# A change to a kernel

A Trainium2 kernel in raw Bass. Each change is traced through the code before it is run; then its result is given, and at the end why.

## The inputs

From the reference program:

~~~python
D_MODEL = 1024
BATCH = 1
SEQ = 512
DEPTH = 2
D_FF = 2816
LN_EPS = 1e-5
RMS_EPS = 1e-6
DEEPNORM_ALPHA = (2 * DEPTH) ** 0.25
DEEPNORM_BETA = (8 * DEPTH) ** -0.25
HALF_STEP = 0.5
N_EVEN = (DEPTH + 1) // 2
N_ODD = DEPTH // 2
NEG = -1e30
BIG = 1e9
ALIBI_MAX_BIAS = 8.0
MLA_HEADS = 8
MLA_Q_RANK = 384
MLA_KV_RANK = 256
MLA_NOPE = 64
MLA_ROPE = 32
MLA_V = 64
ROPE_THETA = 10000.0
MLA_BLOCK = 128
NSA_HEADS = 8
NSA_KV_GROUPS = 2
NSA_HEADS_PER_GROUP = NSA_HEADS // NSA_KV_GROUPS
NSA_HEAD_DIM = 64
CMP_LEN = 32
CMP_STRIDE = 16
CMP_HIDDEN = 256
SEL_BLOCK = 64
SEL_TOPK = 16
WIN = 512
NSA_CHUNK = SEL_BLOCK
DIL_PATTERNS = ((128, 1), (512, 4), (2048, 16))
DIL_GROUPS = 3
DIL_HEADS_PER_GROUP = 4
DIL_HEAD_DIM = 128
DIL_CHUNK = 128
DIL_MAX_WIN = 2048
NSA_KV_WIDTH = NSA_KV_GROUPS * NSA_HEAD_DIM
EVEN_SPLITS = (MLA_Q_RANK, MLA_KV_RANK, MLA_ROPE, NSA_HEADS * NSA_HEAD_DIM) + (NSA_KV_WIDTH,) * 6 + (3 * NSA_HEADS,)
EVEN_IN = sum(EVEN_SPLITS)
~~~

The reference program's inputs, by name, type and shape:

~~~text
x: float32 [1, 512, 1024]
positions: int32 [1, 512]
ln1_g: float32 [2, 1024]
ln1_b: float32 [2, 1024]
ffn1_w_gate: float32 [2, 1024, 2816]
ffn1_w_up: float32 [2, 1024, 2816]
ffn1_w_down: float32 [2, 2816, 1024]
mix_in_even: float32 [1, 1024, 1976]
mla_q_norm: float32 [1, 384]
mla_kv_norm: float32 [1, 256]
mla_w_uq: float32 [1, 384, 768]
mla_w_uk: float32 [1, 256, 512]
mla_w_uv: float32 [1, 256, 512]
nsa_cmp_pos: float32 [1, 32, 64]
nsa_cmp_k_w1: float32 [1, 2048, 256]
nsa_cmp_k_w2: float32 [1, 256, 64]
nsa_cmp_v_w1: float32 [1, 2048, 256]
nsa_cmp_v_w2: float32 [1, 256, 64]
mix_out_even: float32 [1, 1024, 1024]
mix_in_odd: float32 [1, 1024, 4608]
mix_out_odd: float32 [1, 512, 1024]
ln2_g: float32 [2, 1024]
ln2_b: float32 [2, 1024]
ffn2_w_gate: float32 [2, 1024, 2816]
ffn2_w_up: float32 [2, 1024, 2816]
ffn2_w_down: float32 [2, 2816, 1024]
ln3_g: float32 [2, 1024]
ln3_b: float32 [2, 1024]
~~~

## The kernel

This version passes the check below. Parts that the changes do not touch are left out, as marked.

~~~python
from contextlib import ExitStack
import numpy as np
import concourse.bass as bass
from concourse import mybir
F32 = mybir.dt.float32
F32R = mybir.dt.float32r
I32 = mybir.dt.int32
ACT = mybir.ActivationFunctionType
ALU = mybir.AluOpType
AX = mybir.AxisListType
P = 128
D_MODEL, SEQ, DEPTH, D_FF = 1024, 512, 2, 2816
KD = D_MODEL // P
KF = D_FF // P
TT = SEQ // P
ALPHA = (2 * DEPTH) ** 0.25
LN_EPS, RMS_EPS = 1e-5, 1e-6
BIG = 1e30
H = 8
Q_RANK, KV_RANK, NOPE, ROPE = 384, 256, 64, 32
KQ, KV = Q_RANK // P, KV_RANK // P
MLA_SCALE = (NOPE + ROPE) ** -0.5
DH = 64
NSA_SCALE = DH ** -0.5
NC = SEQ // 16 - 1
# ... lines 26 to 28 left out
DG, DHEADS = 3, 4
# ... lines 30 to 32 left out
C_INVD, C_RMS_EPS, C_FREQ, C_TURN, C_PHASE = range(5)
# ... lines 34 to 36 left out
PI2_C = float(2 * np.pi - PI2_A - PI2_B)
PI_SAFE = float(np.nextafter(np.float32(np.pi), np.float32(0)))
class Store:
    pass
RAW, SPLIT = 4, 2
UNIT = KD * P
LEAD = SPLIT
# ... lines 44 to 50 stand in the diff
VG = 2 * 2 * DH + 24
# ... lines 52 to 58 stand in the diff
U_EVEN = len(FFN_W)
U_ODD = 3 * len(FFN_W) + EVEN_UNITS
N_UNITS = len(WIDTH)
LN_OF_FFN = (0, 2, 3, 5)
GU_STEPS = KF // 2
DN_STEPS = 2
DN_UNITS = 12
def load_unit(sp, t, u, src, width, d=0):
    sp.wait_ge(t.units_split, d + (u + 1))
    sp.dma_start(t.raw[:, u % RAW, :width], src).then_inc(t.raw_landed[u % RAW], 16)
def split_hi(act, t, u, d=0):
    if u >= N_UNITS:
        return
    act.wait_ge(t.raw_landed[u % RAW], d * (16 // RAW) + 16 * (u // RAW + 1))
    act.wait_ge(t.units_used, d + (u + 1))
    act.activation(t.whi[:, u % SPLIT, :WIDTH[u]], t.raw[:, u % RAW, :WIDTH[u]],
                   ACT.Copy).then_inc(t.units_hi, 1)
def split_lo(dve, t, u, d=0):
    if u >= N_UNITS:
        return
    dve.wait_ge(t.units_hi, d + (u + 1))
    dve.tensor_tensor(t.wlo[:, u % SPLIT, :WIDTH[u]], t.raw[:, u % RAW, :WIDTH[u]],
                      t.whi[:, u % SPLIT, :WIDTH[u]].bitcast(F32), ALU.subtract
                      ).then_inc(t.units_split, 1)
def split_ready(pe, t, u, d=0):
    pe.wait_ge(t.units_split, d + (RAW + u + 1))
def used(eng, t, u, d=0):
    eng.wait_ge(t.units_used, d + (SPLIT + u + 1))
def product3(pe, out, wh, wl, xh, xl, start, stop):
    pe.matmul(out, wl, xh, start=start, stop=False)
    pe.matmul(out, wh, xl, start=False, stop=False)
    return pe.matmul(out, wh, xh, start=False, stop=stop)
def ffn_sync(sp, t, f):
# ... lines 92 to 97 left out
    with sp.Fori(0, DN_STEPS) as i:
        for j in range(DN_UNITS):
            m, part = divmod(j, 3)
            row = t.w_down[f][bass.ds(4 * i + m, 1)].rearrange("a p n -> p (a n)")
            at, w = DN_STARTS[part] * P, DN_BLOCKS[part] * P
            load_unit(sp, t, u0 + 2 * KF + j, row[:, at:at + w], w, DN_UNITS * i)
def first_pair(pe, t, u0, banks, x_ready):
    split_ready(pe, t, u0 + 1)
    for k in range(KD):
        pe.wait_ge(x_ready, k + 1)
        b = slice(k * P, k * P + P)
        for j in range(2):
# ... lines 110 to 112 left out
            if k == KD - 1:
                last.then_inc(t.units_used, 1)
def ffn_tensor(pe, t, f, x_ready):
    u0, ln = U_FFN[f], LN_OF_FFN[f]
    pe.sem_inc(t.h_mul[f], 2)
    pe.sem_inc(t.z_done[ln], 2)
    def gate_up(j, i):
# ... lines 120 to 127 left out
        last.then_inc(t.units_used, 1)
# ... lines 129 to 135 left out
    with pe.Fori(0, DN_STEPS) as i:
        for j in range(DN_UNITS):
            m, part = divmod(j, 3)
            split_ready(pe, t, u1 + j, DN_UNITS * i)
            if part == 0:
                pe.wait_ge(t.z_done[ln], 4 * i + (m + 1))
# ... lines 142 to 149 left out
            last.then_inc(t.units_used, 1)
# ... lines 151 to 226 left out
def norm_tensor(pe, t, ln):
# ... lines 228 to 237 left out
    pe.wait_ge(t.z_done[ln], KD + 2)
# ... lines 239 to 241 left out
    for n, (b, src) in enumerate(((7, t.zsum), (6, t.sq))):
        pe.wait_ge(t.diag, TT * 2 * ln + TT * (n + 1))
        pe.matmul(t.bank[b][:, :], t.ones[:, :], src[:, :], start=True, stop=True).then_inc(t.maps, 1)
def norm_scalar(act, t, ln):
# ... lines 246 to 248 left out
    act.wait_ge(t.z_done[ln], KD + 2)
    act.activation(t.sq[:, :], t.xt[:, KD - 1, :], ACT.Square).then_inc(t.last_sq, 1)
# ... lines 251 to 253 left out
    for k in range(KD) if ln < 5 else ():
        act.wait_ge(t.norm_b, KD * ln + k + 1)
        act.activation(t.xh[:, k, :], t.norm_tmp[k % 2][:, :], ACT.Identity,
                       bias=t.gains[:, 2 * which + 1, layer, k:k + 1],
                       scale=t.gains[:, 2 * which, layer, k:k + 1]).then_inc(t.x_hi[ln], 1)
def norm_vector(dve, t, ln):
# ... lines 260 to 265 left out
    dve.tensor_tensor(t.stats[:, :], t.part_stats[:, :], t.bank[7][:, 0:8], ALU.add).then_inc(c, 1)
    dve.wait_ge(c, 6 * ln + 2)
    dve.tensor_tensor(t.mu2[:, :], t.stats[:, 0:4], t.stats[:, 0:4], ALU.mult).then_inc(c, 1)
# ... lines 269 to 272 left out
    dve.reciprocal(t.rstd[:, :], t.std[:, :]).then_inc(c, 1)
    dve.wait_ge(c, 6 * ln + 5)
    for i in range(TT):
        dve.tensor_scalar(t.zsum[:, i * P:i * P + P], t.ident[:, :], t.rstd[:, i:i + 1], None,
                          ALU.mult).then_inc(t.diag, 1)
    dve.scalar_tensor_tensor(t.nmr[:, :], t.stats[:, 0:4], -1.0, t.rstd[:, :], ALU.mult,
                             ALU.mult).then_inc(c, 1)
    dve.wait_ge(c, 6 * ln + 6)
    for i in range(TT):
        dve.tensor_scalar(t.sq[:, i * P:i * P + P], t.ident[:, :], t.nmr[:, i:i + 1], None,
                          ALU.mult).then_inc(t.diag, 1)
    which, layer = ln % 3, ln // 3
    for k in range(KD + 2):
        if k < KD:
            dve.wait_ge(t.maps, 2 * ln + 1)
            dve.tensor_tensor(t.xt[:, k, :], t.xt[:, k, :], t.bank[7][:, :], ALU.mult).then_inc(t.norm_a, 1)
        if 1 <= k <= KD:
# ... lines 290 to 296 left out
            dve.tensor_tensor(t.norm_tmp[n % 2][:, :], t.xt[:, n, :], t.bank[6][:, :],
                              ALU.add).then_inc(t.norm_b, 1)
        if k >= 2:
            n = k - 2
            dve.wait_ge(t.norm_b, KD * ln + n + 1)
            dve.tensor_scalar(t.xt[:, n, :], t.norm_tmp[n % 2][:, :], t.gains[:, 2 * which, layer, n:n + 1],
                              t.gains[:, 2 * which + 1, layer, n:n + 1], ALU.mult,
                              ALU.add).then_inc(t.norm_c, 1)
# ... lines 305 to 310 left out
def out_proj_tile(pe, t, ln, m, wh, wl, oh, ol, tiles, o_ready):
    pe.wait_ge(t.z_done[ln], m + 1)
    pe.wait_ge(o_ready[0], o_ready[1])
    for k in range(tiles):
        b = slice(k * P, k * P + P)
        last = product3(pe, t.bank[4 + m % 2][:, :], wh[:, b], wl[:, b], oh[:, k, :], ol[:, k, :],
                        k == 0, k == tiles - 1)
    return last
def mixer_residual(dve, t, ln, m):
    dve.scalar_tensor_tensor(t.xt[:, m, :], t.xt[:, m, :], ALPHA, t.bank[4 + m % 2][:, :],
                             ALU.mult, ALU.add).then_inc(t.z_done[ln], 1)
T_BANKS = 2
PT_SLOTS = 4
def plan_items(raw_items):
    fill = chunk = 0
    items = []
    for n, it in enumerate(raw_items):
        runs, col = [], 0
        for q, k, d, coef, width in it["runs"]:
            at = 0
            while at < width:
                w = min(width - at, 512 - col % 512)
                runs.append((fill + col // 512, col % 512, col, w, q, k[:, at:at + w], d[:, at:at + w], coef))
                at, col = at + w, col + w
        fills = range(fill, fill + -(-col // 512))
        fill = fills[-1] + 1
        chunks, c0 = [], 0
        for b in range(0, len(it["blocks"]), 4):
            part = it["blocks"][b:b + 4]
            cols, here = c0, []
            for w, v in part:
                here.append((cols, w, v))
                cols += w
            chunks.append((chunk, b, here))
            chunk, c0 = chunk + 1, cols
        item = Store()
# ... lines 347 to 352 stand in the diff
    for f in it.fills:
        if f >= len(a.score):
            pe.wait_ge(a.scores_read, f - len(a.score) + 1)
        runs = [r for r in it.runs if r[0] == f]
        for _, bc, _, w, q, k, _, _ in runs:
            last = pe.matmul(a.score[f % len(a.score)][:, bc:bc + w], q, k, start=True, stop=True)
        last.then_inc(a.scores_ready, 1)
def turn_tensor(pe, a, it, c):
    chunk, _, blocks = it.chunks[c]
    pe.wait_ge(a.probs_ready, it.n + 1)
    if chunk >= T_BANKS:
        pe.wait_ge(a.pt_ready, chunk - T_BANKS + 1)
    for j, (col, w, _) in enumerate(blocks):
        last = pe.transpose(a.turn[chunk % T_BANKS][0:w, j * P:j * P + P],
                            a.s[:, it.n % a.slots, col:col + w], a.ident[:, :])
    last.then_inc(a.turned, 1)
def values_tensor(pe, a, it, c):
# ... lines 370 to 376 stand in the diff
                         a.pt[0:w, chunk % PT_SLOTS, j * P:j * P + P],
                         start=it.first and b0 + j == 0, stop=it.last and b0 + j == it.n_blocks - 1)
    last.then_inc(a.values_done, 1)
def attention_tensor(pe, a, items):
    for it in items[:a.lead]:
        scores_tensor(pe, a, it)
    behind = []
    for it in items:
        if it.n + a.lead < len(items):
            scores_tensor(pe, a, items[it.n + a.lead])
        for c in range(len(it.chunks)):
            turn_tensor(pe, a, it, c)
            behind.append((it, c))
            if len(behind) > 2:
# ... lines 391 to 470 stand in the diff
        s = a.s[:, it.n % a.slots, 0:it.width]
        g.wait_ge(a.inv_ready, 2 * (it.n + 1))
        g.tensor_scalar(s, s, a.inv[:, c], 1.0, ALU.mult, ALU.mult).then_inc(a.probs_ready, 1)
KPE, XCMP, KSW, QN, VSW, HCMP, UK, KC, VC, UV, UQ = 5, 6, 10, 12, 16, 20, 24, 28, 29, 30, 34
RMS_AFTER = 8
def emptied(n):
    return n + 1 if n < HCMP else n + 1 - (UK - HCMP)
def even_sync(sp, t):
    e = t.even
    for u in range(EVEN_UNITS):
        if u < VSW:
            src = t.ev_in[u]
        elif u < 19:
            src = t.ev_vg[:, VG_TILES[u - VSW][0] * VG:VG_TILES[u - VSW][1] * VG]
        elif u < 27:
            src = t.ev_w1[u - 19]
        elif u < 29:
            src = (t.ev_uk, t.ev_uv)[u - 27]
        elif u < 33:
            src = t.ev_uq[u - 29]
        else:
            src = t.ev_out[u - 33]
# ... lines 493 to 498 left out
def even_tensor(pe, t, x_ready):
    e = t.even
    def tile(n):
        if HCMP <= n - 4 < UK:
            pe.wait_ge(e.gelu, n - 3 - HCMP)
        elif n >= 4:
            pe.wait_ge(e.evac, emptied(n - 4))
        return t.bank[n % 4]
    def unit(u):
        split_ready(pe, t, U_EVEN + u)
        s = (U_EVEN + u) % SPLIT
        return t.whi[:, s, :], t.wlo[:, s, :]
    first_pair(pe, t, U_EVEN, t.bank[0:2], x_ready)
    for u in range(2, EVEN_IN_UNITS):
# ... lines 513 to 527 left out
        last.then_inc(t.units_used, 1)
# ... lines 529 to 534 left out
    for kind in range(2):
        for m in range(2):
            bank = tile(HCMP + 2 * kind + m)
            for half in range(2):
# ... lines 539 to 545 left out
                last.then_inc(t.units_used, 1)
    wh, wl = unit(27)
    for m in range(4):
        bank = tile(UK + m)
# ... lines 550 to 554 left out
        last.then_inc(e.tile_done if m < 3 else t.units_used, 1)
    bank = tile(KC)
    pe.wait_ge(e.gelu, 4)
    for m in range(2):
        last = pe.matmul(bank[:, 0:NB], t.w2k[:, m, :], e.gel[:, 0, m, :], start=m == 0, stop=m == 1)
    last.then_inc(e.tile_done, 1)
    bank = tile(VC)
# ... lines 562 to 565 left out
    last.then_inc(e.tile_done, 1)
    wh, wl = unit(28)
    for i in range(TT):
        bank = tile(UV + i)
# ... lines 570 to 573 left out
        last.then_inc(e.tile_done if i < TT - 1 else t.units_used, 1)
    for v in range(UQ_UNITS):
        wh, wl = unit(29 + v)
        for hh in range(2):
# ... lines 578 to 583 left out
            last.then_inc(t.units_used if hh else e.tile_done, 1)
    pe.wait_ge(e.evac, emptied(UQ + H - 1))
    pe.wait_ge(e.k_rot, H)
    attention_tensor(pe, e, e.items)
    pe.sem_inc(t.z_done[1], 2)
    for m in range(KD):
        wh, wl = unit(33 + m)
        out_proj_tile(pe, t, 1, m, wh, wl, t.xh, t.xl, KD, (e.o_ready, KD)).then_inc(t.units_used, 1)
def even_vector(dve, t):
    e = t.even
    def rope(bank, tab, out):
        dve.tensor_tensor(e.ra[64:96, :], bank[64:96, :], tab[64:96, :], ALU.mult).then_inc(e.rope, 1)
        dve.tensor_tensor(e.rb[64:96, :], bank[96:128, :], tab[96:128, :], ALU.mult).then_inc(e.rope, 1)
# ... lines 597 to 599 left out
    def empty(n, last):
        last.then_inc(e.evac, 1)
    for u in range(EVEN_UNITS - KD):
        split_lo(dve, t, U_EVEN + u + LEAD)
        if u < EVEN_IN_UNITS:
# ... lines 605 to 618 left out
            if u < VSW:
                last.then_inc(e.evac, 1)
            for i in range(TT) if u == EVEN_IN_UNITS - 1 else ():
                dve.tensor_copy(e.vn[:, :, i, :], t.bank[i][:, 0:2 * P].rearrange("p (a n) -> p a n", a=2))
                dve.tensor_copy(e.gate[:, i * 24:i * 24 + 24], t.bank[i][:, 2 * P:VG]).then_inc(e.evac, 1)
            if u in (RMS_AFTER + 1, RMS_AFTER + 2):
                r = u - RMS_AFTER - 1
                dve.wait_ge(e.rms_std, r + 1)
                dve.reciprocal(e.rs[:, r, :], e.rs[:, r, :]).then_inc(e.rms_inv, 1)
            if u == RMS_AFTER + 4:
                dve.wait_ge(e.rms_inv, 2)
                for x in range(KV + KQ):
                    dve.scalar_tensor_tensor(e.craw[:, x, :], e.craw[:, x, :], t.rms_g[:, x:x + 1],
                                             e.rs[:, 0 if x < KV else 1, :], ALU.mult,
                                             ALU.mult).then_inc(e.c_full, 1)
# ... lines 634 to 643 left out
        elif u == 27:
            dve.wait_ge(e.gate_exp, 1)
            dve.tensor_scalar(e.gate[:, :], e.gate[:, :], 1.0, None, ALU.add).then_inc(e.gate_step, 1)
            dve.wait_ge(e.gate_step, 1)
            dve.reciprocal(e.gate[:, :], e.gate[:, :]).then_inc(e.gate_step, 1)
            dve.wait_ge(e.gate_step, 2)
            dve.tensor_scalar(e.gate[:, 0:H], e.gate[:, 0:H], t.cmp_valid[:, 0:1], None,
                              ALU.mult).then_inc(e.gate_step, 1)
            for m in range(4):
                if m < 3:
                    dve.wait_ge(e.tile_done, m + 1)
# ... lines 655 to 657 left out
                dve.tensor_copy(e.kt[0:64, 2 * m + 1, :], t.bank[(UK + m) % 4][64:128, :]).then_inc(e.evac, 1)
            dve.wait_ge(e.tile_done, 4)
            dve.tensor_copy(e.kc[:, :], t.bank[KC % 4][:, 0:NB]).then_inc(e.evac, 1)
            dve.wait_ge(e.tile_done, 5)
            dve.tensor_copy(e.vc[0:NC, :], t.bank[VC % 4][0:NC, 0:2 * DH]).then_inc(e.evac, 1)
        elif u == 28:
            for i in range(TT):
                if i < TT - 1:
                    dve.wait_ge(e.tile_done, 6 + i)
                else:
                    used(dve, t, U_EVEN + u)
                dve.tensor_copy(e.vm[:, i, :], t.bank[(UV + i) % 4][:, :]).then_inc(e.evac, 1)
        elif u >= 29:
            for h in (2 * (u - 29), 2 * (u - 29) + 1):
                bank = t.bank[(UQ + h) % 4]
                if h % 2:
                    used(dve, t, U_EVEN + u)
                else:
                    dve.wait_ge(e.tile_done, 9 + h // 2)
                dve.tensor_scalar(e.qt[0:64, h, :], bank[0:64, :], MLA_SCALE, None, ALU.mult)
                dve.wait_ge(e.evac, emptied(UQ + h - 1))
                rope(bank, t.rope_q, e.qt[64:96, h, :]).then_inc(e.evac, 1)
# ... lines 680 to 686 stand in the diff
        mixer_residual(dve, t, 1, m)
def even_scalar(act, t):
    e = t.even
    for u in range(EVEN_UNITS - KD):
        split_hi(act, t, U_EVEN + u + LEAD)
        if 1 <= u <= KV + KQ:
            x = u - 1
            act.wait_ge(e.evac, x + 1)
# ... lines 695 to 697 left out
        if u == RMS_AFTER:
            for r in range(2):
                act.wait_ge(e.rms_sum, (KV, KV + KQ)[r])
                act.activation(e.rs[:, r, :], t.bank[4 + r][:, :], ACT.Sqrt,
                               bias=t.cst[:, C_RMS_EPS:C_RMS_EPS + 1]).then_inc(e.rms_std, 1)
        if u == RMS_AFTER + 5:
            for x in range(KV + KQ):
                act.wait_ge(e.c_full, x + 1)
                act.activation(e.ch[:, x, :], e.craw[:, x, :], ACT.Copy).then_inc(e.c_hi, 1)
        if u == 16:
            for kind in range(2):
                act.wait_ge(e.b_full, kind + 1)
                act.activation(e.bh[:, kind, :, :], e.bf[:, kind, :, :], ACT.Copy).then_inc(e.b_hi, 1)
        if u in (20, 22, 24, 26):
            m = (u - 20) // 2
            used(act, t, U_EVEN + u)
            act.activation(e.gel[:, m // 2, m % 2, :], t.bank[(HCMP + m) % 4][:, 0:NB],
                           ACT.Gelu_apprx_tanh).then_inc(e.gelu, 1)
# ... lines 716 to 722 stand in the diff
    for i in range(TT):
        w = width(i)
        if t.n_dist:
            g.wait_ge(t.dist_step, t.n_dist)
        t.n_dist += 1
        g.tensor_scalar(t.dist[:, 0:w], keys(i), t.neg_pos_q[:, i:i + 1], -1.0, ALU.add,
                        ALU.mult).then_inc(t.dist_step, 1)
        g.wait_ge(t.dist_step, t.n_dist)
        g.wait_ge(*mask_ready)
        t.n_dist += 1
        g.tensor_tensor(out[:, i, 0:w], out[:, i, 0:w], t.dist[:, 0:w], ALU.add
                        ).then_inc(t.dist_step, 1)
def even_gpsimd(g, t):
    e = t.even
    for kind in range(2):
        g.wait_ge(e.evac, XCMP + 2 * kind + 2)
        for m in range(CMP_K):
            src = e.x[:, kind, :, 2 * m:2 * m + 16 * (NC - 1) + 1:16]
# ... lines 741 to 746 left out
    g.wait_ge(t.units_used, SPLIT + U_EVEN + 27)
    g.wait_ge(t.dist_step, t.n_dist)
# ... lines 749 to 752 left out
def even_items(t):
    e = t.even
    raw = []
    for pair in range(H // 2):
        for i in range(TT):
            for h in (2 * pair, 2 * pair + 1):
# ... lines 759 to 761 left out
                place = (pair, DH * (h % 2), DH, i)
                end = pair if i == TT - 1 and h % 2 else None
                gate = lambda br: e.gate[:, i * 24 + br * H + h:i * 24 + br * H + h + 1]
                slope = -NSA_SLOPES[h]
                raw.append(dict(runs=[(q, e.kc[r, grp * NC:grp * NC + NC], e.distc[:, i, :], slope, NC)],
                                blocks=[(NC, e.vc[0:NC, grp * DH:grp * DH + DH])], gate=gate(0),
                                place=place, first=True, last=False, fill_end=None))
                for br in range(2):
                    raw.append(dict(runs=[(q, e.kn[r, br, 0:L], e.dist[:, i, 0:L], slope, L)],
                                    blocks=[(P, e.vn[:, br, j, grp * DH:grp * DH + DH]) for j in range(i + 1)],
                                    gate=gate(1 + br), place=place, first=False, last=br == 1,
                                    fill_end=end if br else None))
    for pair in range(H // 2):
        for i in range(TT):
            for h in (2 * pair, 2 * pair + 1):
                L = (i + 1) * P
                raw.append(dict(runs=[(e.qt[0:96, h, i * P:i * P + P], e.kt[0:96, h, 0:L], e.mask[:, SEQ - L:SEQ], -1.0, L)],
                                blocks=[(P, e.vm[:, j, h * DH:h * DH + DH]) for j in range(i + 1)],
                                place=(4 + pair, DH * (h % 2), DH, i), first=True, last=True,
                                fill_end=4 + pair if i == TT - 1 and h % 2 else None))
# ... lines 782 to 794 stand in the diff
            used(sp, t, U_ODD)
            for n in range(DG):
                sp.dma_start(t.odd.dist[n][:, :, :], t.dil_mask[n]).then_inc(t.masks_in[1], 16)
# ... lines 798 to 806 stand in the diff
        n, part = divmod(u, 4)
        split_ready(pe, t, U_ODD + u)
        s = (U_ODD + u) % SPLIT
        if n == 2 and part == 0:
            pe.wait_ge(o.evac, TT)
        for kk in range(2):
# ... lines 813 to 819 left out
        last.then_inc(t.units_used, 1)
    def unit(u):
        split_ready(pe, t, U_ODD + V_UNITS + u)
        s = (U_ODD + V_UNITS + u) % SPLIT
        bank = t.bank[ODD_BANKS[u % 2]]
        pe.wait_ge(o.evac, DG * TT + max(u - 1, 0))
        for k in range(KD):
            b = slice(k * P, k * P + P)
# ... lines 828 to 863 stand in the diff
        split_lo(dve, t, U_ODD + u + LEAD)
        if u % 4 == 3:
            used(dve, t, U_ODD + u)
# ... lines 867 to 907 stand in the diff
def odd_gpsimd(g, t):
    o = t.odd
    for n in range(DG):
        distances_gpsimd(g, t, o.dist[n], (t.masks_in[1], 48), lambda i: odd_keys(n, i)[1],
                         lambda i: t.pos_k[:, odd_keys(n, i)[0]:(i + 1) * P])
    attention_gpsimd(g, o, o.items)
def odd_items(t):
# ... lines 915 to 921 stand in the diff
                runs.append((o.q[:, side, n, i * P:i * P + P], o.k[:, side, n, first:first + w], o.dist[n][:, i, 0:w],
                             -DIL_SLOPES[n * DHEADS + hp], w))
# ... lines 924 to 930 stand in the diff
    dve.wait_ge(t.consts_in, t.n_consts)
    def step(n, ins):
        ins.then_inc(c, 1)
        dve.wait_ge(c, n)
    step(1, dve.tensor_scalar(t.neg_pos_q[:, :], t.pos_qi[:, :], -1.0, None, ALU.mult))
    step(2, dve.tensor_copy(t.pos_k[:, :], t.pos_ki[:, :]))
    step(3, dve.tensor_scalar(ang[:, :], t.pos_k[:, :], t.cst[:, C_FREQ:C_FREQ + 1], None, ALU.mult))
# ... lines 938 to 950 left out
def input_hi(act, t):
    for k in range(KD):
        act.wait_ge(t.x_in[k], 16)
        act.activation(t.xh[:, k, :], t.xt[:, k, :], ACT.Copy).then_inc(t.in_hi, 1)
def input_lo(g, t):
    for k in range(KD):
        g.wait_ge(t.in_hi, k + 1)
        g.tensor_tensor(t.xl[:, k, :], t.xt[:, k, :], t.xh[:, k, :].bitcast(F32),
                        ALU.subtract).then_inc(t.in_ready, 1)
def trunk(nc, d, out):
    t = Store()
    t.n_dist = 0
    t.x_t, t.w_gate, t.w_up, t.w_down = d["x_t"], d["w_gate"], d["w_up"], d["w_down"]
# ... lines 964 to 970 stand in the diff
        def sb(name, shape, dtype=F32, scope=ctx):
            return scope.enter_context(nc.sbuf_tensor(name, shape, dtype))
        def sem(name):
            return ctx.enter_context(nc.semaphore(name))
        def sems(name, n):
            return [sem(f"{name}_{i}") for i in range(n)]
        t.xt = sb("xt", [P, KD, SEQ])
# ... lines 978 to 980 left out
        t.whi = sb("whi", [P, SPLIT, UNIT], F32R)
        t.wlo = sb("wlo", [P, SPLIT, UNIT], F32R)
# ... lines 983 to 992 left out
        t.ident = sb("ident", [P, P])
# ... lines 994 to 1019 left out
        e.n_rope, e.ident = 0, t.ident
        e.lead, e.slots, e.copy_lag, e.out_lag = 5, 7, 3, 6
        with ExitStack() as scope:
# ... lines 1023 to 1044 left out
            with ExitStack() as part:
                e.craw = sb("e_craw", [P, KV + KQ, SEQ], F32, part)
                e.ch = sb("e_ch", [P, KV + KQ, SEQ], F32R, part)
                e.cl = sb("e_cl", [P, KV + KQ, SEQ], F32R, part)
                e.rs = sb("e_rs", [P, 2, SEQ], F32, part)
            e.s = sb("e_s", [P, e.slots, SEQ], F32, scope)
            e.pt = sb("e_pt", [P, PT_SLOTS, 4 * P], F32, scope)
# ... lines 1052 to 1058 stand in the diff
            o.v = sb("o_v", [P, TT, DG, DHEADS * P], F32, scope)
            o.dist = [sb(f"o_dist{n}", [P, TT, 2 * P if n == 0 else SEQ], F32, scope) for n in range(DG)]
            o.s = sb("o_s", [P, o.slots, 10 * P], F32, scope)
            o.pt = sb("o_pt", [P, PT_SLOTS, 4 * P], F32, scope)
            o.oh = sb("o_oh", [P, DHEADS, SEQ], F32R, scope)
            o.ol = sb("o_ol", [P, DHEADS, SEQ], F32R, scope)
            o.nmax, o.den, o.inv = (sb(n, [P, o.slots], F32, scope) for n in ("o_nmax", "o_den", "o_inv"))
        o.ktile = [0, 1, 2, 3]
        t.bank = [ctx.enter_context(nc.psum_tensor(f"bank{i}", [P, 512], F32)) for i in range(8)]
        e.score, e.turn, e.obank = t.bank[0:4], t.bank[4:6], t.bank[6:8]
        o.score, o.obank, o.turn = t.bank[0:3], t.bank[5:6], t.bank[6:8]
        t.consts_in, t.out_stored = sem("consts_in"), sem("out_stored")
        t.setup, t.sin_done, t.in_hi, t.in_ready = (sem(n) for n in ("setup", "sin_done", "in_hi", "in_ready"))
        t.units_hi, t.units_split, t.units_used = (sem(n) for n in ("units_hi", "units_split", "units_used"))
        t.dist_step = sem("dist_step")
        t.x_in, t.raw_landed, t.masks_in = sems("x_in", KD), sems("raw_landed", RAW), sems("masks_in", 2)
        t.h_mul, t.h_hi, t.h_ready, t.silu_done = (sems(n, 4) for n in ("h_mul", "h_hi", "h_ready", "silu_done"))
        t.z_done, t.acc = (sems(n, 6) for n in ("z_done", "acc"))
        t.x_hi, t.x_ready = (sems(n, 6) for n in ("x_hi", "x_ready"))
        t.col_sums, t.col, t.std_done, t.last_sq, t.diag, t.maps = (sem(n) for n in (
            "col_sums", "col", "std_done", "last_sq", "diag", "maps"))
        t.norm_a, t.norm_b, t.norm_c = (sem(n) for n in ("norm_a", "norm_b", "norm_c"))
        for a, name in ((e, "e"), (o, "o")):
            a.scores_ready, a.scores_read = sem(name + "_scores_ready"), sem(name + "_scores_read")
            a.max_ready, a.exp_done, a.inv_ready, a.probs_ready = (sem(f"{name}_{n}") for n in (
                "max_ready", "exp_done", "inv_ready", "probs_ready"))
            a.turned, a.pt_ready, a.values_done = (sem(f"{name}_{n}") for n in ("turned", "pt_ready", "values_done"))
            a.o_hi, a.o_ready, a.evac = (sem(f"{name}_{n}") for n in ("o_hi", "o_ready", "evac"))
        e.tile_done, e.squared, e.rms_sum, e.rms_std, e.rms_inv = (sem("e_" + n) for n in (
            "tile_done", "squared", "rms_sum", "rms_std", "rms_inv"))
        e.c_full, e.c_hi, e.c_lo, e.b_full, e.b_hi, e.b_lo = (sem("e_" + n) for n in (
# ... lines 1090 to 1096 stand in the diff
        def _(sp):
            ffn_sync(sp, t, 0)
            even_sync(sp, t)
            ffn_sync(sp, t, 1)
            ffn_sync(sp, t, 2)
            odd_sync(sp, t)
            ffn_sync(sp, t, 3)
            for k in range(KD):
                sp.wait_ge(t.norm_c, KD * 5 + k + 1)
                sp.dma_start(out[k], t.xt[:, k, :]).then_inc(t.out_stored, 16)
            sp.wait_ge(t.out_stored, 16 * KD)
        @block.tensor
        def _(pe):
            pe.sem_inc(t.units_used, SPLIT)
# ... lines 1111 to 1123 left out
        def _(act):
            for k in range(KD):
                act.dma_start(t.xt[:, k, :], t.x_t[k]).then_inc(t.x_in[k], 16)
# ... lines 1127 to 1143 left out
        def _(dve):
# ... lines 1145 to 1161 left out
        def _(g):
            for dst, src in small:
                g.dma_start(dst, src).then_inc(t.consts_in, 16)
# ... lines 1165 to 1179 left out
def constants():
# ... lines 1181 to 1187 left out
    for i in range(TT):
        first, w = odd_keys(0, i)
        win[:, i, :w] = full[:, i, first:first + w]
    half = ROPE // 2
# ... lines 1192 to 1196 left out
    turn = np.zeros(P)
# ... lines 1198 to 1211 left out
def blocks(w):
    k, m = w.shape
    return np.ascontiguousarray(w.reshape(k // P, P, m // P, P).transpose(2, 1, 0, 3)).reshape(m // P, P, -1)
def rows(w):
    k, m = w.shape
    return np.ascontiguousarray(w.reshape(k // P, P, m).transpose(1, 0, 2)).reshape(P, -1)
def layouts(inp):
# ... lines 1219 to 1231 left out
    cut = np.split(w, np.cumsum([Q_RANK, KV_RANK, ROPE, H * DH] + [2 * DH] * 6), axis=1)
    c_q, c_kv, k_pe, q, k_c, v_c, k_s, v_s, k_w, v_w, gate = cut
    half = ROPE // 2
# ... lines 1235 to 1252 left out
    uq = np.concatenate([uq, uq[..., NOPE + half:], uq[..., NOPE:NOPE + half]], axis=2)
    a["ev_uq"] = np.ascontiguousarray(blocks(uq.reshape(Q_RANK, H * P)).reshape(UQ_UNITS, 2, P, -1)
                                      .transpose(0, 2, 1, 3)).reshape(UQ_UNITS, P, -1)
    a["c_rms_g"] = np.ascontiguousarray(np.concatenate([inp["mla_kv_norm"][0], inp["mla_q_norm"][0]])
                                        .reshape(KV + KQ, P).T)
    a["ev_out"] = blocks(inp["mix_out_even"][0])
    od = inp["mix_in_odd"][0].reshape(D_MODEL, 3, DG, DHEADS, P)
# ... lines 1260 to 1267 stand in the diff
         for n, a in arrays.items()}
    for n in ("w_gate", "w_up", "w_down"):
        d[n] = [d[f"{n}{f}"] for f in range(4)]
    d["dil_mask"] = [d[f"dil_mask{n}"] for n in range(DG)]
    out = nc.dram_tensor("out_t", (KD, P, SEQ), F32, kind="ExternalOutput").ap()
    trunk(nc, d, out)
def kernel(**inputs):
# ... lines 1275 to 1282 left out
~~~

## The check

Each version is built for the chip and then run in the instruction-level simulator with its race detector on. The run must end, and the outputs must be finite and agree with the reference within bounds. A version can fail by a data race, a semaphore race, a deadlock, NaN or inf, wrong values, a read of memory that it has not written, or a refusal by the build. The simulator fills memory that was never written with NaN and refuses most reads of bytes that still belong to an earlier tile.

## Change 1, to the kernel above

~~~diff
--- before.py
+++ after.py
@@ -44,7 +44,8 @@
 EVEN_IN_UNITS, EVEN_CMP_UNITS, UQ_UNITS = 19, 8, 4
 EVEN_UNITS = EVEN_IN_UNITS + EVEN_CMP_UNITS + 2 + UQ_UNITS + KD
 ODD_IN_UNITS = 3 * DG * DHEADS
-ODD_UNITS = ODD_IN_UNITS + KD // 2
+ODD_OUT_UNITS = KD // 2 + 1
+ODD_UNITS = ODD_IN_UNITS + ODD_OUT_UNITS
 DN_BLOCKS = (8, 7, 7)
 DN_STARTS = (0, 8, 15)
 FFN_W = [KD * P] * (2 * KF) + [b * P for b in DN_BLOCKS] * KD
@@ -52,7 +53,7 @@
 VG_TILES = ((0, 3), (3, 6), (6, 8))
 EVEN_W = ([KD * P] * 16 + [(b - a) * VG for a, b in VG_TILES] + [KD * P] * EVEN_CMP_UNITS + [KV * 512] * 2
           + [2 * KQ * P] * UQ_UNITS + [KD * P] * KD)
-ODD_W = [KD * P] * ODD_UNITS
+ODD_W = [KD * P] * ODD_IN_UNITS + [2 * (DHEADS - 1) * P] * (KD // 2) + [KD * P]
 WIDTH = FFN_W + EVEN_W + FFN_W + FFN_W + ODD_W + FFN_W
 U_FFN = [0, len(FFN_W) + EVEN_UNITS, 2 * len(FFN_W) + EVEN_UNITS,
          3 * len(FFN_W) + EVEN_UNITS + ODD_UNITS]
@@ -347,6 +348,7 @@
         item.n, item.runs, item.fills, item.width, item.chunks = n, runs, fills, col, chunks
         item.n_blocks, item.gate, item.place = len(it["blocks"]), it.get("gate"), it["place"]
         item.first, item.last, item.fill_end = it["first"], it["last"], it["fill_end"]
+        item.opens = it.get("opens", it["first"] and it["place"][3] == 0)
         items.append(item)
     return items
 def scores_tensor(pe, a, it):
@@ -370,7 +372,7 @@
     chunk, b0, blocks = it.chunks[c]
     pe.wait_ge(a.pt_ready, chunk + 1)
     ofill, row, rows, slot = it.place
-    if it.first and c == 0 and slot == 0 and ofill >= len(a.obank):
+    if it.opens and c == 0 and ofill >= len(a.obank):
         pe.wait_ge(a.o_ready, ofill - len(a.obank) + 1)
     for j, (_, w, v) in enumerate(blocks):
         last = pe.matmul(a.obank[ofill % len(a.obank)][row:row + rows, slot * P:slot * P + P], v,
@@ -391,80 +393,74 @@
                 values_tensor(pe, a, *behind.pop(0))
     for it, c in behind:
         values_tensor(pe, a, it, c)
-def attention_vector(dve, a, items, lag, between):
-    def softmax_max(it):
-        if it.n >= a.slots:
-            dve.wait_ge(a.turned, items[it.n - a.slots].chunks[-1][0] + 1)
-        for f in it.fills:
-            dve.wait_ge(a.scores_ready, f + 1)
-            runs = [r for r in it.runs if r[0] == f]
-            for _, bc, sc, w, _, _, d, coef in runs:
-                last = dve.scalar_tensor_tensor(a.s[:, it.n % a.slots, sc:sc + w], d, coef,
-                                                a.score[f % len(a.score)][:, bc:bc + w], ALU.mult, ALU.add)
-            last.then_inc(a.scores_read, 1)
-        dve.wait_ge(a.scores_read, it.fills[-1] + 1)
-        dve.tensor_reduce(a.nmax[:, it.n % a.slots:it.n % a.slots + 1], a.s[:, it.n % a.slots, 0:it.width],
-                          AX.X, ALU.max, negate=True).then_inc(a.max_ready, 1)
-    def scale(it):
-        c = slice(it.n % a.slots, it.n % a.slots + 1)
-        dve.wait_ge(a.exp_done, it.n + 1)
-        one = dve.reciprocal(a.inv[:, c], a.den[:, c])
-        if it.gate is None:
-            one.then_inc(a.inv_ready, 2)
-        else:
-            one.then_inc(a.inv_ready, 1)
-            dve.wait_ge(a.inv_ready, 2 * it.n + 1)
-            dve.tensor_tensor(a.inv[:, c], a.inv[:, c], it.gate, ALU.mult).then_inc(a.inv_ready, 1)
-    def output_lo(it):
-        f = it.fill_end
+def softmax_max(dve, a, it):
+    if it.n >= a.slots:
+        dve.wait_ge(a.turned, a.items[it.n - a.slots].chunks[-1][0] + 1)
+    for f in it.fills:
+        dve.wait_ge(a.scores_ready, f + 1)
+        runs = [r for r in it.runs if r[0] == f]
+        for _, bc, sc, w, _, _, d, coef in runs:
+            last = dve.scalar_tensor_tensor(a.s[:, it.n % a.slots, sc:sc + w], d, coef,
+                                            a.score[f % len(a.score)][:, bc:bc + w], ALU.mult, ALU.add)
+        last.then_inc(a.scores_read, 1)
+    dve.wait_ge(a.scores_read, it.fills[-1] + 1)
+    dve.tensor_reduce(a.nmax[:, it.n % a.slots:it.n % a.slots + 1], a.s[:, it.n % a.slots, 0:it.width],
+                      AX.X, ALU.max, negate=True).then_inc(a.max_ready, 1)
+def softmax_scale(dve, a, it):
+    c = slice(it.n % a.slots, it.n % a.slots + 1)
+    dve.wait_ge(a.exp_done, it.n + 1)
+    one = dve.reciprocal(a.inv[:, c], a.den[:, c])
+    if it.gate is None:
+        one.then_inc(a.inv_ready, 2)
+    else:
+        one.then_inc(a.inv_ready, 1)
+        dve.wait_ge(a.inv_ready, 2 * it.n + 1)
+        dve.tensor_tensor(a.inv[:, c], a.inv[:, c], it.gate, ALU.mult).then_inc(a.inv_ready, 1)
+def output_lo(dve, a, it):
+    f = it.fill_end
+    if f is not None:
         dve.wait_ge(a.o_hi, f + 1)
         dve.tensor_tensor(a.ol[:, a.ktile[f], :], a.obank[f % len(a.obank)][:, :],
                           a.oh[:, a.ktile[f], :].bitcast(F32), ALU.subtract).then_inc(a.o_ready, 1)
+def attention_vector(dve, a, items):
     late = a.out_lag + 1
     for it in items:
-        softmax_max(it)
-        if it.n >= lag:
-            scale(items[it.n - lag])
-        between(it.n)
-        if it.n >= late and items[it.n - late].fill_end is not None:
-            output_lo(items[it.n - late])
-    if lag:
-        scale(items[-1])
+        softmax_max(dve, a, it)
+        if it.n >= 1:
+            softmax_scale(dve, a, items[it.n - 1])
+        if it.n >= late:
+            output_lo(dve, a, items[it.n - late])
+    softmax_scale(dve, a, items[-1])
     for it in items[len(items) - late:]:
-        if it.fill_end is not None:
-            output_lo(it)
-def attention_scalar(act, a, items, between):
-    def exponent(it):
-        c = slice(it.n % a.slots, it.n % a.slots + 1)
-        act.wait_ge(a.max_ready, it.n + 1)
-        if it.n >= a.slots:
-            act.wait_ge(a.inv_ready, 2 * (it.n - a.slots + 1))
-        s = a.s[:, it.n % a.slots, 0:it.width]
-        act.activation(s, s, ACT.Exp, bias=a.nmax[:, c], accum_out=a.den[:, c]).then_inc(a.exp_done, 1)
-    def copy_out(it):
-        for chunk, _, blocks in it.chunks:
-            w, cols = blocks[0][1], len(blocks) * P
-            act.wait_ge(a.turned, chunk + 1)
-            if chunk >= PT_SLOTS:
-                act.wait_ge(a.values_done, chunk - PT_SLOTS + 1)
-            act.activation(a.pt[0:w, chunk % PT_SLOTS, 0:cols], a.turn[chunk % T_BANKS][0:w, 0:cols],
-                           ACT.Copy).then_inc(a.pt_ready, 1)
-    def output_hi(it):
-        f = it.fill_end
+        output_lo(dve, a, it)
+def exponent(act, a, it):
+    c = slice(it.n % a.slots, it.n % a.slots + 1)
+    act.wait_ge(a.max_ready, it.n + 1)
+    if it.n >= a.slots:
+        act.wait_ge(a.inv_ready, 2 * (it.n - a.slots + 1))
+    s = a.s[:, it.n % a.slots, 0:it.width]
+    act.activation(s, s, ACT.Exp, bias=a.nmax[:, c], accum_out=a.den[:, c]).then_inc(a.exp_done, 1)
+def copy_out(act, a, it):
+    for chunk, _, blocks in it.chunks:
+        w, cols = blocks[0][1], len(blocks) * P
+        act.wait_ge(a.turned, chunk + 1)
+        if chunk >= PT_SLOTS:
+            act.wait_ge(a.values_done, chunk - PT_SLOTS + 1)
+        act.activation(a.pt[0:w, chunk % PT_SLOTS, 0:cols], a.turn[chunk % T_BANKS][0:w, 0:cols],
+                       ACT.Copy).then_inc(a.pt_ready, 1)
+def output_hi(act, a, it):
+    f = it.fill_end
+    if f is not None:
         act.wait_ge(a.values_done, it.chunks[-1][0] + 1)
         act.activation(a.oh[:, a.ktile[f], :], a.obank[f % len(a.obank)][:, :], ACT.Copy).then_inc(a.o_hi, 1)
-    for it in items:
-        exponent(it)
-        between(it.n)
-        if it.n >= a.copy_lag:
-            copy_out(items[it.n - a.copy_lag])
-        if it.n >= a.out_lag and items[it.n - a.out_lag].fill_end is not None:
-            output_hi(items[it.n - a.out_lag])
-    for n in range(len(items), len(items) + a.out_lag):
-        if n - a.copy_lag < len(items):
-            copy_out(items[n - a.copy_lag])
-        if items[n - a.out_lag].fill_end is not None:
-            output_hi(items[n - a.out_lag])
+def attention_scalar(act, a, items):
+    for n in range(len(items) + a.out_lag):
+        if n < len(items):
+            exponent(act, a, items[n])
+        if 0 <= n - a.copy_lag < len(items):
+            copy_out(act, a, items[n - a.copy_lag])
+        if n >= a.out_lag:
+            output_hi(act, a, items[n - a.out_lag])
 def attention_gpsimd(g, a, items):
     for it in items:
         c = slice(it.n % a.slots, it.n % a.slots + 1)
@@ -680,7 +676,7 @@
     dve.wait_ge(t.masks_in[0], 48)
     dve.wait_ge(t.dist_step, 4 * TT)
     dve.wait_ge(e.gate_step, 3)
-    attention_vector(dve, e, e.items, 1, lambda n: None)
+    attention_vector(dve, e, e.items)
     for m in range(KD):
         split_lo(dve, t, U_EVEN + EVEN_UNITS - KD + m + LEAD)
         used(dve, t, U_EVEN + EVEN_UNITS - KD + m)
@@ -716,7 +712,7 @@
         if u == 26:
             act.wait_ge(e.evac, HCMP)
             act.activation(e.gate[:, :], e.gate[:, :], ACT.Exp, scale=-1.0).then_inc(e.gate_exp, 1)
-    attention_scalar(act, e, e.items, lambda n: None)
+    attention_scalar(act, e, e.items)
     for m in range(KD):
         split_hi(act, t, U_EVEN + EVEN_UNITS - KD + m + LEAD)
 def distances_gpsimd(g, t, out, mask_ready, width, keys):
@@ -782,13 +778,14 @@
     return plan_items(raw)
 HEAD_UNITS = 2 * DG
 V_UNITS = 4 * DG
-AHEAD = (1, 1, 2, 2)
-def odd_units_after(n):
-    hp, i = divmod(n, TT)
-    if hp + 1 >= DHEADS:
-        return range(0)
-    first = HEAD_UNITS * (hp + 1) + sum(AHEAD[:i])
-    return range(first, first + AHEAD[i])
+BEFORE = 2
+BETWEEN = (2, 1, 1) + (1, 2, 2, 1) * (DHEADS - 2)
+def odd_units_between(n):
+    first = HEAD_UNITS + BEFORE + sum(BETWEEN[:n])
+    return range(first, first + (BETWEEN[n] if n < len(BETWEEN) else 0))
+def odd_pairs_between(n):
+    v = n - (DHEADS - 1) * TT
+    return range(v, v + 1) if v >= 0 else range(0)
 def odd_sync(sp, t):
     for u in range(ODD_UNITS):
         if u == 6:
@@ -798,9 +795,10 @@
         if u < V_UNITS:
             src = t.od_v[u]
         else:
-            src = t.od_qk[u - V_UNITS] if u < ODD_IN_UNITS else t.od_out[u - ODD_IN_UNITS]
+            src = t.od_qk[u - V_UNITS] if u < ODD_IN_UNITS else t.od_out[u - ODD_IN_UNITS] if u < ODD_UNITS - 1 else t.od_last
         load_unit(sp, t, U_ODD + u, src, ODD_W[u])
 ODD_BANKS = (3, 4)
+IN_EVACS = DG * TT + HEAD_UNITS * DHEADS
 def odd_tensor(pe, t, x_ready):
     o = t.odd
     for u in range(V_UNITS):
@@ -828,36 +826,52 @@
             last = product3(pe, bank[:, :], t.whi[:, s, b], t.wlo[:, s, b], t.xh[:, k, :],
                             t.xl[:, k, :], k == 0, k == KD - 1)
         last.then_inc(t.units_used, 1)
-    def between(n):
-        for u in odd_units_after(n):
-            unit(u)
-        if n % TT == TT - 1 and n + 1 < len(o.items):
-            pe.wait_ge(o.evac, DG * TT + HEAD_UNITS * (n // TT + 2))
+    def pair(v):
+        u = U_ODD + ODD_IN_UNITS + v
+        split_ready(pe, t, u)
+        pe.wait_ge(o.o_ready, DHEADS - 1)
+        for half in range(2):
+            m = 2 * v + half
+            pe.wait_ge(o.evac, IN_EVACS + m - 1)
+            for k in range(DHEADS - 1):
+                at = (half * (DHEADS - 1) + k) * P
+                b = slice(at, at + P)
+                last = product3(pe, t.bank[ODD_BANKS[m % 2]][:, :], t.whi[:, u % SPLIT, b],
+                                t.wlo[:, u % SPLIT, b], o.oh[:, k, :], o.ol[:, k, :], k == 0, k == DHEADS - 2)
+            last.then_inc(t.units_used if half else o.tile_done, 1)
     for u in range(HEAD_UNITS):
         unit(u)
     pe.wait_ge(o.evac, DG * TT + HEAD_UNITS)
-    odd_attention_tensor(pe, o, o.items, between)
+    scores_tensor(pe, o, o.items[0])
+    unit(HEAD_UNITS)
+    scores_tensor(pe, o, o.items[1])
+    unit(HEAD_UNITS + 1)
+    for it in o.items:
+        last = len(it.chunks) - 1
+        for c in range(last + 1):
+            turn_tensor(pe, o, it, c)
+            if c:
+                values_tensor(pe, o, it, c - 1)
+        for u in odd_units_between(it.n):
+            unit(u)
+        values_tensor(pe, o, it, last)
+        if it.n + 2 < len(o.items):
+            if (it.n + 2) % TT == 0:
+                pe.wait_ge(o.evac, DG * TT + HEAD_UNITS * ((it.n + 2) // TT + 1))
+            scores_tensor(pe, o, o.items[it.n + 2])
+        for v in odd_pairs_between(it.n):
+            pair(v)
     pe.sem_inc(t.z_done[4], 2)
-    for v in range(KD // 2):
-        u = ODD_IN_UNITS + v
-        split_ready(pe, t, U_ODD + u)
-        s = (U_ODD + u) % SPLIT
-        for half in range(2):
-            b = slice(half * 4 * P, (half + 1) * 4 * P)
-            last = out_proj_tile(pe, t, 4, 2 * v + half, t.whi[:, s, b], t.wlo[:, s, b], o.oh, o.ol,
-                                 DHEADS, (o.o_ready, DHEADS))
-            last.then_inc(t.units_used if half else o.half_done, 1)
-def odd_attention_tensor(pe, a, items, between):
-    scores_tensor(pe, a, items[0])
-    for it in items:
-        between(it.n)
-        for c in range(len(it.chunks)):
-            turn_tensor(pe, a, it, c)
-            if c:
-                values_tensor(pe, a, it, c - 1)
-        if it.n + 1 < len(items):
-            scores_tensor(pe, a, items[it.n + 1])
-        values_tensor(pe, a, it, len(it.chunks) - 1)
+    u = U_ODD + ODD_UNITS - 1
+    split_ready(pe, t, u)
+    pe.wait_ge(o.evac, IN_EVACS + KD)
+    pe.wait_ge(o.o_ready, DHEADS)
+    for m in range(KD):
+        b = slice(m * P, m * P + P)
+        pe.wait_ge(t.z_done[4], m + 1)
+        product3(pe, t.bank[ODD_BANKS[m % 2]][:, :], t.whi[:, u % SPLIT, b], t.wlo[:, u % SPLIT, b],
+                 o.oh[:, DHEADS - 1, :], o.ol[:, DHEADS - 1, :], True, True
+                 ).then_inc(t.units_used if m == KD - 1 else o.tile_done, 1)
 def odd_vector(dve, t):
     o = t.odd
     for u in range(V_UNITS):
@@ -867,41 +881,72 @@
             for i in range(TT):
                 dve.tensor_copy(o.v[:, i, u // 4, :], t.bank[4 * (u // 4 % 2) + i][:, :]).then_inc(o.evac, 1)
     def unit(u):
-        split_lo(dve, t, U_ODD + V_UNITS + u + LEAD)
         hp, r = divmod(u, HEAD_UNITS)
         kind, grp = divmod(r, DG)
         bank, side = t.bank[ODD_BANKS[u % 2]], hp % 2
         if hp >= 2 and r == 0:
-            dve.wait_ge(o.values_done, o.items[TT * (hp - 1) - 1].chunks[-1][0] + 1)
+            dve.wait_ge(o.scores_ready, o.items[TT * (hp - 1) - 1].fills[-1] + 1)
         used(dve, t, U_ODD + V_UNITS + u)
         if kind == 0:
             last = dve.tensor_scalar(o.q[:, side, grp, :], bank[:, :], DIL_SCALE, None, ALU.mult)
         else:
             last = dve.tensor_copy(o.k[:, side, grp, :], bank[:, :])
         last.then_inc(o.evac, 1)
+        split_lo(dve, t, U_ODD + V_UNITS + u + LEAD)
+    def pair(v):
+        u = U_ODD + ODD_IN_UNITS + v
+        for half in range(2):
+            m = 2 * v + half
+            if half:
+                used(dve, t, u)
+            else:
+                dve.wait_ge(o.tile_done, v + 1)
+            dve.scalar_tensor_tensor(t.xt[:, m, :], t.xt[:, m, :], ALPHA, t.bank[ODD_BANKS[m % 2]][:, :],
+                                     ALU.mult, ALU.add).then_inc(o.evac, 1)
+        split_lo(dve, t, u + LEAD)
     for u in range(HEAD_UNITS):
         unit(u)
-    def between(n):
-        for u in odd_units_after(n):
+    dve.wait_ge(t.dist_step, (4 + 2 * DG) * TT)
+    softmax_max(dve, o, o.items[0])
+    softmax_scale(dve, o, o.items[0])
+    for u in range(HEAD_UNITS, HEAD_UNITS + BEFORE):
+        unit(u)
+    for it in o.items:
+        if it.n + 1 < len(o.items):
+            softmax_max(dve, o, o.items[it.n + 1])
+            softmax_scale(dve, o, o.items[it.n + 1])
+        for u in odd_units_between(it.n):
             unit(u)
-    dve.wait_ge(t.dist_step, (4 + 2 * DG) * TT)
-    attention_vector(dve, o, o.items, 0, between)
-    for v in range(KD // 2):
-        split_lo(dve, t, U_ODD + ODD_IN_UNITS + v + LEAD)
-        dve.wait_ge(o.half_done, v + 1)
-        mixer_residual(dve, t, 4, 2 * v)
-        used(dve, t, U_ODD + ODD_IN_UNITS + v)
-        mixer_residual(dve, t, 4, 2 * v + 1)
+        output_lo(dve, o, it)
+        for v in odd_pairs_between(it.n):
+            pair(v)
+    u = U_ODD + ODD_UNITS - 1
+    dve.wait_ge(o.evac, IN_EVACS + KD)
+    split_lo(dve, t, u + LEAD)
+    for m in range(KD):
+        if m == KD - 1:
+            used(dve, t, u)
+        else:
+            dve.wait_ge(o.tile_done, KD // 2 + m + 1)
+        dve.tensor_tensor(t.xt[:, m, :], t.xt[:, m, :], t.bank[ODD_BANKS[m % 2]][:, :],
+                          ALU.add).then_inc(t.z_done[4], 1)
 def odd_scalar(act, t):
     o = t.odd
     for u in range(V_UNITS + HEAD_UNITS):
         split_hi(act, t, U_ODD + u + LEAD)
-    def between(n):
-        for u in odd_units_after(n):
+    exponent(act, o, o.items[0])
+    for u in range(HEAD_UNITS, HEAD_UNITS + BEFORE):
+        split_hi(act, t, U_ODD + V_UNITS + u + LEAD)
+    for it in o.items:
+        copy_out(act, o, it)
+        if it.n + 1 < len(o.items):
+            exponent(act, o, o.items[it.n + 1])
+        for u in odd_units_between(it.n):
             split_hi(act, t, U_ODD + V_UNITS + u + LEAD)
-    attention_scalar(act, o, o.items, between)
-    for v in range(KD // 2):
-        split_hi(act, t, U_ODD + ODD_IN_UNITS + v + LEAD)
+        output_hi(act, o, it)
+        for v in odd_pairs_between(it.n):
+            split_hi(act, t, U_ODD + ODD_IN_UNITS + v + LEAD)
+    split_hi(act, t, U_ODD + ODD_UNITS - 1 + LEAD)
 def odd_keys(g, i):
     first = max(i * P - DIL[g][0], 0)
     return first, (i + 1) * P - first
@@ -915,7 +960,7 @@
     o = t.odd
     raw = []
     for hp in range(DHEADS):
-        for i in range(TT):
+        for i in reversed(range(TT)):
             runs, blocks, side = [], [], hp % 2
             for n in range(DG):
                 first, w = odd_keys(n, i)
@@ -924,7 +969,7 @@
                 blocks += [(P, o.v[:, j, n, hp * P:hp * P + P]) for j in range(first // P, i + 1)]
             raw.append(dict(runs=runs,
                             blocks=blocks, place=(hp, 0, P, i), first=True, last=True,
-                            fill_end=hp if i == TT - 1 else None))
+                            opens=i == TT - 1, fill_end=hp if i == 0 else None))
     return plan_items(raw)
 def start_vector(dve, t):
     c, ang, turns = t.setup, t.lnbuf[0], t.lnbuf[1]
@@ -964,7 +1009,7 @@
     t.ev_in, t.ev_vg, t.ev_w1, t.ev_uk, t.ev_uv = (d[n] for n in (
         "ev_in", "ev_vg", "ev_w1", "ev_uk", "ev_uv"))
     t.ev_uq, t.ev_out = d["ev_uq"], d["ev_out"]
-    t.od_v, t.od_qk, t.od_out = d["od_v"], d["od_qk"], d["od_out"]
+    t.od_v, t.od_qk, t.od_out, t.od_last = (d["od_" + n] for n in ("v", "qk", "out", "last"))
     t.tri_mask, t.causal_mask, t.cmp_mask, t.dil_mask = (d[n] for n in (
         "tri_mask", "causal_mask", "cmp_mask", "dil_mask"))
     with ExitStack() as ctx:
@@ -1052,7 +1097,7 @@
         e.oh, e.ol = t.xh, t.xl
         e.ktile = [4, 5, 6, 7, 0, 1, 2, 3]
         o = t.odd = Store()
-        o.ident, o.slots, o.copy_lag, o.out_lag = t.ident, 3, 0, 0
+        o.ident, o.slots = t.ident, 3
         with ExitStack() as scope:
             o.q = sb("o_q", [P, 2, DG, SEQ], F32, scope)
             o.k = sb("o_k", [P, 2, DG, SEQ], F32, scope)
@@ -1090,7 +1135,7 @@
             "c_full", "c_hi", "c_lo", "b_full", "b_hi", "b_lo"))
         e.gelu, e.gate_exp, e.gate_step, e.rope, e.k_rot = (sem("e_" + n) for n in (
             "gelu", "gate_exp", "gate_step", "rope", "k_rot"))
-        o.half_done = sem("o_half_done")
+        o.tile_done = sem("o_tile_done")
         e.items, o.items = even_items(t), odd_items(t)
         block = ctx.enter_context(nc.Block())
         @block.sync
@@ -1260,8 +1305,10 @@
     a["od_qk"] = blocks(od[:, :2].transpose(0, 3, 1, 2, 4).reshape(D_MODEL, -1))
     a["od_v"] = np.ascontiguousarray(od[:, 2].reshape(4, 2, P, DG, DHEADS * P).transpose(3, 0, 2, 1, 4)
                                      ).reshape(V_UNITS, P, 2 * DHEADS * P)
-    a["od_out"] = np.ascontiguousarray(blocks(inp["mix_out_odd"][0]).reshape(KD // 2, 2, P, -1)
+    rest = (DHEADS - 1) * P
+    a["od_out"] = np.ascontiguousarray(blocks(inp["mix_out_odd"][0][:rest]).reshape(KD // 2, 2, P, -1)
                                        .transpose(0, 2, 1, 3)).reshape(KD // 2, P, -1)
+    a["od_last"] = rows(inp["mix_out_odd"][0][rest:])
     return a
 def build(nc, arrays):
     d = {n: nc.dram_tensor(n, a.shape, mybir.dt.from_np(a.dtype), kind="ExternalInput").ap()
~~~

### Trace

1. The hunks, in order.
- Unit tables: `ODD_OUT_UNITS = KD // 2 + 1`, so the odd layer grows from 40 to 41 units. Four units become 768 wide and one new unit is 1024 wide.
- `plan_items`: new `item.opens`. `values_tensor`: the o_ready wait is now keyed on it.
- Attention helpers become top-level functions; `lag` and `between` are gone.
- Even calls drop those arguments.
- `BEFORE`, `BETWEEN` and `odd_pairs_between` replace `AHEAD`. `odd_sync` loads `od_last`.
- `odd_tensor`: scores run two items ahead, `pair(v)` projects three heads during the last head, and a final loop adds head 3. It touches banks 0-2 (score), 3-4, 5, 6-7 and evac, tile_done, z_done[4], units_used.
- `odd_vector` and `odd_scalar`: matching orders, with `split_lo` after the copy.
- `odd_items`: i reversed, `opens`/`fill_end` at i=3/i=0.
- Store `d["od_last"]`, slots 3, semaphore tile_done, the layouts.

2. Shapes and widths. `ODD_W` has 36+4+1 = 41 entries, equal to `ODD_UNITS`. `blocks` of the 384-row matrix gives (8, P, 384), regrouped to (4, P, 768), matching `2 * (DHEADS - 1) * P`. In `pair`, `at = (half * 3 + k) * P` ends at 768. `od_last` from `rows` is (P, 1024), sliced by m*P. Every unit fits `UNIT` = 1024, and `d` is built from `arrays.items()`, so the name exists. U_ODD = 3*68+41 = 245, and U_FFN[3] = 286; slots are taken modulo, and U_FFN[1] = 109 shows that neither parity is special.

3. Even attention. Does merging the loops alter it? `attention_vector` keeps max, scale of n-1, and output_lo of n-7; `output_lo` tests `fill_end` itself. In `attention_scalar`, the range to `len(items) + out_lag` repeats the old tail. `opens` defaults to `it["first"] and it["place"][3] == 0`, the old condition. `a.items` is set before the blocks run. Unchanged.

4. Odd unit counts. BETWEEN sums to 4+6+6 = 16; 6+2+16 = 24 = `HEAD_UNITS * DHEADS`. After n=2, 12 units are issued, and scores of item 4 wait for evac 12+12 = 24. After n=6 there are 18 units, wait 30; after n=10, 24 units, wait 36. Each head is copied before its scores.

5. First trips. Item widths for i=3,2,1,0 are 1280, 1024, 768, 384, giving fills 3,2,2,1 and chunks 3,2,2,1. S0 fills 0-2; S1 fills 3,4 need scores_read 1 and 2, both from `softmax_max` of item 0, which Vector issues before unit 6. Scalar runs exponent 0, then splits units 8 and 9 once units 6 and 7 are used. Tensor then turns item 0, uses units 8 and 9 (evac 19 and 20, copies of units 6 and 7), and issues the last values. `copy_out` of item 0 needs only those turns; exponent 1 follows; scale 1 follows that. No engine waits on a later line.

6. Middle trip n=2/3. Tensor waits evac 24, given by Vector's unit 11, after softmax 3. S3 was issued at the end of n=1, so softmax 3 can run. S4 fills 8-10 need scores_read 8, complete with fill 7 in softmax 3. At n=3, Vector's unit 12 overwrites q/k side 0 after `scores_ready` 8, and head 0's last fill is 7. Only score matmuls read q and k, so that wait covers the reuse. Score slot n%3 waits for the turns of item n-3.

7. Output bank 5. Item 4 is i=3, so `opens` is true and it waits `o_ready` 1. Vector gives that after item 3 (i=0) through `o_hi`. Values of item n finish before item n+1 begins, so the bits cleared by `start` belong to completed groups, which agrees with the Trainium skill's PSUM page: first_mm clears bits, not data. No loss.

8. Pairs, n=12 to 15. pair(0) waits o_ready 3 and evac 36+0-1 = 35, the copy of unit 22 that last used bank 3. m=1 waits 36; m=7 waits 42. Each gives the release of m-2. Splits: unit 36 came after head unit 22, unit 37 after 23, unit 38 after pair(0), unit 39 after pair(1), and unit 40 after pair(2). tile_done reaches 4 and evac reaches 44. In `pair`, `split_lo(dve, t, u + LEAD)` comes after both residual writes, so unit use does not depend on it.

9. The closing loop. Tensor waits evac 44 and o_ready 4, then per m: `pe.wait_ge(t.z_done[4], m + 1)`, starting from the `pe.sem_inc(t.z_done[4], 2)`. So m=0 and m=1 run at once; m=2 needs 3, one increment by Vector. `units_used` rises only at `m == KD - 1`; the other trips raise tile_done to 5, 6, and so on.

10. What does Vector do before its first z_done increment? It waits evac 44, then runs `split_lo(dve, t, u + LEAD)` with u = U_ODD+40 = 285. This is unit 287, below `N_UNITS`, so the early return does not apply. It waits `t.units_hi` >= 288. Only Scalar's `split_hi(act, t, U_ODD + ODD_UNITS - 1 + LEAD)` supplies that count, and it waits `t.units_used` >= 288. The counter starts at SPLIT = 2 and gains one per unit: after unit 284 it stands at 2+285 = 287. The 288th comes from unit 285, the last unit itself, at m=7.

11. So the circle is as follows. Tensor at m=2 waits z_done[4] >= 3. Vector can give it only in the loop after `split_lo`. Vector waits units_hi 288, Scalar waits units_used 288, and Tensor gives that at m=7, which itself needs z_done 8, or six Vector adds. Could another increment break it? The sync engine does not touch these; gpsimd has finished its items. The replaced loop escaped because each unit covered two m and its second m needed only the adds of earlier units. Here one unit spans eight m over two banks.

12. Remaining places. Does the final `t.bank[ODD_BANKS[m % 2]]` reuse conflict? evac 44 covers the pairs, and z_done covers m-2. The read of xt after the pair writes is covered by Vector's wait on evac 44. `product3` with True, True keeps `start` on its first matmul only and `stop` on its last. Legal operands: Vector reads one PSUM input in each new instruction. No buffer grows.

13. Weighing: no race or illegal operand was found ahead of the end of the odd mixer, and the early schedule advances on its counters. The circle in step 11 does not depend on timing, so every schedule should stop after the first two projection matmul groups of the last unit. The forecast is a hang, with Tensor, Vector and Scalar each waiting on another.

Verdict before the run: it deadlocks (chance of passing: 3 in 100).

### Result

The version deadlocked.

~~~text
DeadlockException: Deadlock detected!
simulate(): machine quiescent with 51 timeline(s) still parked — deadlock:
  core 0 I-11619: parked on SemWait { wait: SyncWait { sync_type: semaphore, id: 106, ant_name: Some("units_hi"), wait_mode: sem_ge_imm, wait_value: Some(288), wait_reg: None }, receive_overhead_ns: 7 }
  core 0 I-12875: parked on SemWait { wait: SyncWait { sync_type: semaphore, id: 144, ant_name: Some("z_done_4"), wait_mode: sem_ge_reg, wait_value: None, wait_reg: Some("Pool_tmp_12663") }, receive_overhead_ns: 8 }
  core 0 I-6489: parked on SemWait { wait: SyncWait { sync_type: semaphore, id: 144, ant_name: Some("z_done_4"), wait_mode: sem_ge_imm, wait_value: Some(3), wait_reg: None }, receive_overhead_ns: 29 }
[cut]
~~~

## Trying a fix

Steps 10 and 11 found this fault: `units_hi` >= 288 is Vector's wait in the closing `split_lo`, and `z_done_4` >= 3 is Tensor's at m=2. Pool's register wait is likely downstream; the message is cut. Vector must add all eight tiles before splitting unit 287.

~~~diff
--- before.py
+++ after.py
@@ -923,5 +923,4 @@
     u = U_ODD + ODD_UNITS - 1
     dve.wait_ge(o.evac, IN_EVACS + KD)
-    split_lo(dve, t, u + LEAD)
     for m in range(KD):
         if m == KD - 1:
@@ -931,4 +930,5 @@
         dve.tensor_tensor(t.xt[:, m, :], t.xt[:, m, :], t.bank[ODD_BANKS[m % 2]][:, :],
                           ALU.add).then_inc(t.z_done[4], 1)
+    split_lo(dve, t, u + LEAD)
 def odd_scalar(act, t):
     o = t.odd
~~~

Each add now needs only Tensor's product, and the product of m=7 needs six adds, so `units_used` reaches 288 and Scalar then Vector split unit 287. The number and order of splits stay the same, and no buffer grows. Scalar still waits in `split_hi` before its norm work, which Tensor's projection does not need. The risk is a fault in the closing sums or the following norm, which the deadlock kept from running; `evac` 44 and the `tile_done` counts seem to cover the sums. Chance of passing: 88 in 100.

The patched version passed the check.

The run confirms that the cycle is gone and that the closing sums and the following norm agree with the reference; the patched version was not run on a chip. The patch cures the fault and keeps the new schedule. "Vector must add all eight tiles" is too strong: m=7 needs six adds, so the split could also stand between the sixth add and the seventh.

## Why change 1 failed

An in-order queue must not wait, ahead of an increment, for an event that itself needs that increment. The rule follows from the code. Before the change each projection unit covered two tiles, and its second product needed only adds of earlier units, so a split ahead of the adds was safe. A chip would hang too: the same counters bind it, and the hang-debugging page of the Trainium skill lists an unsatisfiable set of semaphore waits as a cause. Not run on a chip.

The trace in hindsight. The trace's forecast of a deadlock was right. Step 10 decided it by counting 287 available against 288 needed, and step 11 closed the circle through `z_done[4]`. The printed lines of the message show the waits of Vector and Tensor; Scalar's wait for `units_used` 288 is not among them and is read from `split_hi`. The recounts hold: `U_ODD` 245, unit 287 below the 354 of `N_UNITS`, evac 44, and z_done 8 at m = 7 after six adds. Step 5's widths use `DIL`, whose definition is left out. Step 11 says of gpsimd that it "has finished its items"; its code after the mixer is left out, but the message shows Pool parked on `z_done_4`, which fits. Reaching the last unit confirms that the earlier schedule in steps 5 to 8 advances, and the pass of the patched version agrees for the simulator.

To carry over. When a change makes one weight unit span more output tiles than there are PSUM banks to hold them, check that no engine that frees those banks waits, through the prefetch of a later unit, for this unit to be finished before it has freed every bank that the unit's remaining tiles need.
